# A transformer layer with recurrent branch, attention and squared-ReLU feed-forward

A Trainium2 kernel in Tile, and a series of changes to it. Each change is traced through the code, then its result is given.

The kernel computes one layer on 256 tokens, with every weight chunk streamed through `Stream`: half chunks are loaded, most of them into `wraw`, then split into a high `F32R` part (`whi`) and a low remainder (`wlo`), so that each product is the sum of three partial products formed in PSUM. Ten of the sixteen chunks in each `down` pass use a seven-product scheme that needs sums of weight blocks. `sums_ahead` is a generator that computes some of these sums early, one step per `work_ahead` call, and parks them in the DRAM pool `shelf`; the others are formed in `split_sums`. Tiles rotate through tagged slots, semaphores are derived from recorded accesses, and `keep_in_program_order` additionally pins chosen instructions. Generators in `waiting` interleave side work with the matmul loops.

## The inputs

The reference program's inputs, by name, type and shape:

~~~text
x: float32 [1, 256, 2048]
positions: int32 [1, 256]
norm_mix_pre: float32 [1, 2048]
w_in: float32 [1, 2048, 10752]
conv_w: float32 [1, 4, 2048]
conv_b: float32 [1, 2048]
w_rg_a: float32 [1, 8, 256, 256]
b_rg_a: float32 [1, 2048]
w_rg_x: float32 [1, 8, 256, 256]
b_rg_x: float32 [1, 2048]
lru_lambda: float32 [1, 2048]
attn_sinks: float32 [1, 32]
w_rnn_proj: float32 [1, 2048, 2048]
w_attn_proj: float32 [1, 2048, 2048]
w_out: float32 [1, 2048, 2048]
norm_mix_post: float32 [1, 2048]
norm_mlp_pre: float32 [1, 2048]
w_mlp_up: float32 [1, 2048, 8192]
w_mlp_down: float32 [1, 8192, 2048]
norm_mlp_post: float32 [1, 2048]
~~~

## The kernel

This version passes the check below. Parts that the changes do not touch are left out, as marked.

~~~python
import numpy as np
import concourse.bass as bass
import concourse.tile as tile
from concourse import mybir
from concourse.masks import make_identity
F32 = mybir.dt.float32
F32R = mybir.dt.float32r
I32 = mybir.dt.int32
AF = mybir.ActivationFunctionType
ALU = mybir.AluOpType
AX = mybir.AxisListType
P = 128
D = 2048
S = 256
TB = 2
KT = 16
NH, NKV, HD = 32, 4, 64
DFF = 8192
EPS = 1e-6
NEG = -1e30
TWO_PI = 6.283185307179586476925286766559
WRAW, WHALF, T2, HELD = 4, 6, 8, 4
SEVEN = (2, 3, 4, 6, 7, 8, 9, 10, 12, 13)
SUMMED = (3, 4, 7, 8, 10, 13)
PAIRS = 16
def two_pi_parts():
    parts, lsb, rest = [], 2.0 ** -3, TWO_PI
    for _ in range(7):
        c = float(np.floor(rest / lsb) * lsb)
        parts.append(c)
        rest -= c
        lsb *= 2.0 ** -6
    return parts
class Ordered:
    def __init__(self, engine, pin):
        self.engine, self.pin = engine, pin
    def __getattr__(self, name):
        method = getattr(self.engine, name)
        return lambda *args, **kw: self.pin(method(*args, **kw))
class Stream:
    def __init__(self, nc, pool, chunks, room, room_t, sums, wide, summed):
        self.nc, self.pool, self.chunks, self.room, self.room_t = nc, pool, chunks, room, room_t
        self.sums, self.wide, self.summed = sums, wide, summed
        self.t = {}
        self.raw, self.parts = {}, {}
        self.loaded = self.split = 0
        self.pin = lambda i: i
        self.pin_load = lambda i: i
        self.high_rooms, self.raw_rooms, self.highs = {}, {}, {}
        self.at = 0
    def load_to(self, n):
        while self.loaded < min(n, 2 * len(self.chunks)):
            j = self.loaded
            c = slice(j % 2 * 1024, j % 2 * 1024 + 1024)
            if j in self.raw_rooms:
                t = self.raw_rooms.pop(j)
            elif j < 2 * EXTRA or j // 2 in self.wide:
                if j % 2 == 0:
                    self.place = self.room(j)
                t = self.place[:, c]
            else:
                t = self.pool.tile([P, 1024], F32, tag="wraw", bufs=WRAW, name=f"wraw{j}")
            if j % 2 and j // 2 in self.summed:
                self.nc.sync.dma_start(t[:, 0:512], self.summed[j // 2][:, 1536:2048])
                self.nc.sync.dma_start(t[:, 512:1024], self.chunks[j // 2][:, 1536:2048])
            else:
                self.pin_load(self.nc.sync.dma_start(t, self.chunks[j // 2][:, c]))
            self.raw[j] = t
            self.loaded += 1
    def split_to(self, n):
        while self.split < min(n, 2 * len(self.chunks)):
            j = self.split
            if j // 2 in self.sums:
                self.split_sums(j)
                self.split += 2
                self.next_sums()
                continue
            self.load_to(j + 1)
            self.parts[j] = self.two_parts(self.raw.pop(j), j)
            self.split += 1
    def high_to(self, n):
        for j in range(self.split, n):
            if j in self.highs:
                continue
            self.load_to(j + 1)
            self.highs[j] = self.high(self.raw[j], j)
    def high(self, src, j):
        hi = self.high_rooms.pop(j, None)
        if hi is None:
            hi = self.pool.tile([P, 1024], F32R, tag="whi", bufs=WHALF, name=f"whi{j}")
        self.pin(self.nc.scalar.copy(hi, src))
        return hi
    def two_parts(self, src, j):
        hi = self.highs.pop(j) if j in self.highs else self.high(src, j)
        lo = self.pool.tile([P, 1024], F32R, tag="wlo", bufs=WHALF, name=f"wlo{j}")
        self.last_low = self.pin(self.nc.vector.tensor_tensor(lo, src, hi.bitcast(F32), ALU.subtract))
        return hi, lo
    def next_sums(self):
        i = self.split // 2
        while i < len(self.chunks) and i not in self.sums and i < self.split // 2 + 4:
            i += 1
        if i in self.summed and 2 * i not in self.t:
            t = self.t[2 * i] = self.room_t("t", 2 * i)
            self.nc.sync.dma_start(t, self.summed[i][:, 0:1536])
    def split_sums(self, j):
        self.load_to(j + 2)
        v = Ordered(self.nc.vector, lambda i: self.pin(i))
        a, b = self.raw.pop(j), self.raw.pop(j + 1)
        l, r = slice(0, 512), slice(512, 1024)
        given = j // 2 in self.summed
        t = self.t.pop(j) if given else self.room_t("t", j)
        hi, lo = [self.room_t(part, j) for part in ("thi", "tlo")]
        if not given:
            one, two = t[:, 0:1024], t[:, 1024:1536]
            v.tensor_tensor(one.rearrange("p (a b) -> p a b", a=2), b[:, l].unsqueeze(1).to_broadcast([P, 2, 512]),
                            a.rearrange("p (a b) -> p a b", a=2), ALU.add)
            v.tensor_tensor(b[:, l], t[:, l], a[:, r], ALU.add)
            v.tensor_tensor(two, b[:, l], b[:, r], ALU.add)
        ahi, alo = self.two_parts(a, j)
        bhi, blo = self.two_parts(b, j + 1)
        self.pin(self.nc.scalar.copy(hi, t))
        v.tensor_tensor(lo, t, hi.bitcast(F32), ALU.subtract)
        names = ("T1", "T2", "T3", "T4") if given else ("T1", "T3", "T4", "T2")
        parts = {"B11": (ahi[:, l], alo[:, l]), "B22": (ahi[:, r], alo[:, r]), names[3]: (bhi[:, l], blo[:, l]),
                 "B21": (bhi[:, r], blo[:, r])}
        for i, name in enumerate(names[0:3]):
            c = slice(i * 512, i * 512 + 512)
            parts[name] = hi[:, c], lo[:, c]
        self.parts[j] = parts
    def ahead(self, j):
        self.split_to(j + AHEAD)
        more = sum(i in self.wide for i in range(j // 2 + 1, (j + WHALF + WRAW) // 2 + 1))
        self.load_to(max(2 * EXTRA, j + WHALF) + WRAW + (4 if more > 1 else 0))
    def half(self, run_ahead=True):
        j = self.at
        self.at += 1
        if run_ahead:
            self.ahead(j)
        else:
            self.split_to(j + 1)
        return self.parts.pop(j)
    def seven(self):
        j = self.at
        self.at += 2
        self.ahead(j)
        return self.parts.pop(j)
PRIO = 300
WARM = 7
WARM_ON = 4
AHEAD = 6
HELD_LAST = 5
R2_AT = 2
OPEN, OPEN_ROOMS = 6, 4
WARM_NORM = 6
EXTRA = 5
def layer(tc, x, g_cols, pos_t, pos_row, inv_freq, vecs, sinks, gains, w_kv, w_q, w_xy, w_rg, w_g, w_rp, w_ap, w_out,
# ... lines 157 to 161 left out
    const = enter(tc.tile_pool(name="const", bufs=1))
    wpool = enter(tc.tile_pool(name="w", bufs=2))
    big = enter(tc.tile_pool(name="big", bufs=4))
    ctx_b = ExitStack()
    more = ctx_b.enter_context(tc.tile_pool(name="more", bufs=8, side="right"))
    psa = enter(tc.tile_pool(name="psa", bufs=2, space=bass.MemoryType.PSUM))
    pairs = [psa, psa]
    mm = nc.tensor.matmul
    fix = tc.keep_in_program_order
    def ordered(*args, **kw):
        return fix(mm(*args, **kw))
    chunks = [w_kv[i] for i in range(4)]
    for g in range(NKV):
        chunks += [w_g[16 + 4 * g + i] for i in range(4)]
        chunks += [w_q[4 * g + i] for i in range(4)]
    def xy_chunks(m):
        return [w_xy[4 * m + i] for i in range(4)] + [w_xy[16 + 4 * m + i] for i in range(4)]
    for m in range(4):
        chunks += xy_chunks(m)
        if m < 2:
            chunks += [w_ap[8 * m + i] for i in range(8)]
        if m < 3:
            chunks += [w_rg[m]]
    chunks += [w_g[i] for i in range(4)] + [w_rg[3]] + [w_g[4 + i] for i in range(4)]
    for j in range(4):
        if j < 2:
            chunks += [w_g[8 + 4 * j + i] for i in range(4)]
        chunks += [w_rp[4 * j + i] for i in range(4)]
    chunks += [w_out[i] for i in range(16)]
    sums, apart, summed, ahead_work = set(), set(), {}, []
    shelf = enter(tc.tile_pool(name="shelf", bufs=1, space=bass.MemoryType.DRAM))
    for f in range(2):
        chunks += [w_up[32 * f + i] for i in range(32)]
        for n in range(2):
            sums.update(len(chunks) + i for i in SEVEN)
            if (f, n) == (1, 0):
                apart.update(len(chunks) + i for i in SEVEN if i not in SUMMED)
            for i in SUMMED:
                place = shelf.tile([P, 2048], F32, name=f"sums{f}{n}{i}")
                summed[len(chunks) + i] = place
                ahead_work.append((w_dn[(2 * f + n) * PAIRS + i], place))
            chunks += [w_dn[(2 * f + n) * PAIRS + i] for i in range(PAIRS)]
    def unit(name, dt=F32R, pool=None):
        return (pool or more).tile([P, 4, 2, S], dt, tag="U8", name=name)
    def flat(t):
        return t.rearrange("p a b c -> p (a b c)")
    rooms_t, places_t = [], []
    def room_t(part, j):
        if part == "t":
            if len(places_t) < 2:
                places_t.append(flat(unit(f"t{j}", F32, big))[:, 0:1536])
            places_t.append(places_t.pop(0))
            return places_t[-1]
        return rooms_t[0].tile([P, 1536], F32R, tag=part, bufs=2, name=f"{part}{j}")
    place_sum = []
    def sums_ahead():
        for src, dst in ahead_work:
            a, b = place_sum[0]()
            v = Ordered(nc.vector, lambda i: ws.pin(i))
            l, r = slice(0, 512), slice(512, 1024)
            for t, c in ((a, slice(0, 1024)), (b, slice(1024, 2048))):
                nc.sync.dma_start(t, src[:, c])
            yield
            v.tensor_tensor(a[:, l], b[:, l], a[:, l], ALU.add)
            v.tensor_tensor(b[:, l], b[:, l], a[:, r], ALU.add)
            yield
            v.tensor_tensor(a[:, r], a[:, l], a[:, r], ALU.add)
            v.tensor_tensor(b[:, r], a[:, r], b[:, r], ALU.add)
            yield
            for t, c in ((a, slice(0, 1024)), (b, slice(1024, 2048))):
                nc.sync.dma_start(dst[:, c], t)
            done.append(dst)
            yield
    done = []
    ahead_steps = sums_ahead()
    def work_ahead(whole=False):
        if not place_sum:
            return
        n = len(done)
        if whole and at_work[0] % 4 == 0:
            return
        while True:
            next(ahead_steps, None)
            at_work[0] += 1
            if not whole or len(done) > n or len(done) == len(ahead_work):
                return
    at_work = [0]
    def room_raw(j):
        return flat(unit(f"wraw{j}", F32, more if j < 2 * EXTRA else big))
    ws = Stream(nc, wpool, chunks, room_raw, room_t, sums, apart, summed)
    def units(name):
        return [unit(f"{name}{i}", F32R, big) for i in range(4)]
    def bank(pool, name):
        return pool.tile([P, 512], F32, tag=pool.name, name=name)
    waiting = []
    def pump(n=1):
        for _ in range(n):
            while waiting:
                try:
                    next(waiting[0])
                    break
                except StopIteration:
                    waiting.pop(0)
    def pair(name):
        pool = pairs[0]
        pairs.append(pairs.pop(0))
        return pool.tile([P, 2, 2, S], F32, tag="pair" + pool.name, name=name)
    def a_pair(acts, out, then=None, ps=None, blocks=(0, 1), mm=mm):
        if ps is None:
            ps = pair("ps")
        parts = [(f, half) + ws.half(False) for f in blocks for half in range(2)]
        for i, (f, half, hi, lo) in enumerate(parts):
            for k in range(8):
                kt = half * 8 + k
                mm(ps[:, f].rearrange("p a b -> p (a b)"), hi[:, k * P : k * P + P],
                   acts[kt // 4][:, kt % 4].rearrange("p a b -> p (a b)"), start=kt == 0, stop=False)
            if i % 2:
                pump()
                if i == 1 and rooms_t:
                    work_ahead()
        n = len(parts)
        for i, (f, half, hi, lo) in enumerate(parts):
            for k in range(8):
                kt = half * 8 + k
                mm(ps[:, f, 1, :], lo[:, k * P : k * P + P], acts[kt // 4][:, kt % 4, 0, :], start=False,
                   stop=kt == KT - 1)
            if i < n - 2:
                ws.ahead(ws.at - n + 1 + i)
            if i % 2:
                pump()
        a_sum(ps, out)
        if then:
            then()
        for i in range(2):
            ws.ahead(ws.at - 1 + i)
        work_ahead()
    def a_sum(ps, out):
        ws.pin(nc.scalar.copy(out, ps[:, :, 1, :]))
        ws.pin(nc.vector.tensor_tensor(out, ps[:, :, 0, :], out, ALU.add))
    def b_step(banks, acts, kt, hi, lo, last, tbs=(0, 1), mm=mm):
        a = acts[kt // 4][:, kt % 4]
        first = kt == 0
        nb = len(banks[tbs[0]])
        for tb in tbs:
            t = slice(tb * P, tb * P + P)
            for n in range(nb):
                mm(banks[tb][n], a[:, 0, t], hi[:, n * 512 : n * 512 + 512], start=first, stop=False)
# ... lines 309 to 312 left out
    def pair_banks(name):
        ps = pair(name)
        return [[ps[:, tb].rearrange("p a b -> p (a b)")] for tb in range(TB)]
    def b_pass512(acts, name, banks=None, often=False):
        banks = banks or [[bank(psb, f"{name}{tb}")] for tb in range(TB)]
        for j in range(8):
            hi, lo = ws.half()
            for i in range(2):
                c = slice(i * 512, i * 512 + 512)
                b_step(banks, acts, 2 * j + i, hi[:, c], lo[:, c], 2 * j + i == KT - 1)
            if often or j % 2:
# ... lines 324 to 327 left out
    order = {}
    def transpose_split(nat, dst, tb, q, ps, fix=lambda i: i):
        t = slice(tb * P, tb * P + P)
        for i in range(4):
            k = 4 * q + i
            fix(nc.tensor.transpose(ps[:, i * P : i * P + P], nat[:, k * P : k * P + P], ident))
        p3 = ps.rearrange("p (a b) -> p a b", a=4)
        hi = dst[q][:, :, 0, t]
        i1 = nc.scalar.copy(hi, p3)
        i2 = nc.vector.tensor_tensor(dst[q][:, :, 1, t], p3, hi.bitcast(F32), ALU.subtract)
        order[tb, q] = i1.ins, i2.ins
    ctx1 = ExitStack()
    pa = ctx1.enter_context(tc.tile_pool(name="pa", bufs=1))
    ctx_ps = ExitStack()
    psb = ctx_ps.enter_context(tc.tile_pool(name="psb", bufs=2, space=bass.MemoryType.PSUM))
    psm = ctx_ps.enter_context(tc.tile_pool(name="psm", bufs=2, space=bass.MemoryType.PSUM))
    def t2(name, dt=F32):
        return pa.tile([P, 512], dt, tag="t2", bufs=T2, name=name)
    x_nat = [flat(unit(f"x{tb}", F32)) for tb in range(TB)]
    x_v = x.rearrange("(t p) d -> t p d", p=P)
    def quarter(q):
        return slice(q * 512, q * 512 + 512)
    pin = ws.pin = tc.keep_in_program_order
    eps = const.tile([P, 1], F32, name="eps")
    nc.vector.memset(eps, EPS)
    ones = pa.tile([P, P], F32, name="ones")
    nc.vector.memset(ones, 1.0)
    gcol = const.tile([P, KT], F32, name="gcol")
    pin(nc.scalar.dma_start(gcol, g_cols))
    def load_x(tb, half):
        c = slice(half * 1024, half * 1024 + 1024)
        return pin(nc.sync.dma_start(x_nat[tb][:, c], x_v[tb][:, c]))
    ws.pin_load = pin
    load_x(0, 0)
# ... lines 362 to 366 left out
    ws.load_to(2 * EXTRA + WRAW)
    ws.pin_load = lambda i: i
    ident = const.tile([P, P], F32, name="ident")
    st = const.tile([P, 32], F32, name="st")
    sq = const.tile([P, 4, TB, 4], F32, name="sqs")
    make_identity(nc, ident)
    pin(nc.scalar.activation(st[:, 31:32], eps, AF.Sqrt))
    def rms(tb, k):
        a = st[:, 4 * k + 2 * tb : 4 * k + 2 * tb + 1]
        b = st[:, 4 * k + 2 * tb + 1 : 4 * k + 2 * tb + 2]
        ws.pin(nc.vector.tensor_reduce(a, sq[:, k, tb, :], AX.X, ALU.add))
        i1 = ws.pin(nc.scalar.activation(b, a, AF.Sqrt, bias=eps, scale=1.0 / D))
        i2 = ws.pin(nc.vector.reciprocal(a, b))
        return a
    kv = [[bank(psb, f"kv{tb}")] for tb in range(TB)]
    def dummies(n):
        for i in range(n):
            pin(mm(kv[1][0][:, 0:P], ones, ones, start=True, stop=True))
    hT = units("hT")
    wide_banks = [pair("front") for i in range(2)]
    def front_bank(i):
        return wide_banks[i % 2][:, i // 2].rearrange("p a b -> p (a b)")
    xT = {}
    def square(tb, q, v=False):
        c = quarter(q)
        if v:
            pin(nc.vector.scalar_tensor_tensor(t2("j"), x_nat[tb][:, c], 1.0, x_nat[tb][:, c], ALU.mult, ALU.mult,
                                               accum_out=sq[:, 0, tb, q : q + 1]))
        else:
            pin(nc.scalar.activation(t2("j"), x_nat[tb][:, c], AF.Square, accum_out=sq[:, 0, tb, q : q + 1]))
    def turn(key, ps, tiles):
        xT[key] = ps
        for i, (tb, k) in enumerate(tiles):
            pin(nc.tensor.transpose(ps[:, i * P : i * P + P], x_nat[tb][:, k * P : k * P + P], ident))
    def act(k, part, t=slice(0, S)):
        return hT[k // 4][:, k % 4, part, t]
    def quad(tb, q, low):
        t = slice(tb * P, tb * P + P)
        for i in range(4):
            k = 4 * q + i
            src = xT[tb, q][:, i * P : i * P + P]
            if low:
                pin(nc.vector.scalar_tensor_tensor(act(k, 1, t), src, gcol[:, k : k + 1], act(k, 0, t).bitcast(F32),
                                                   ALU.mult, ALU.subtract))
            else:
                pin(nc.scalar.activation(act(k, 0, t), src, AF.Copy, scale=gcol[:, k : k + 1]))
    def both(j, low):
        for i in range(2):
            k = 2 * j + i
            src = xT[j][:, i * S : i * S + S]
            if low:
                pin(nc.vector.scalar_tensor_tensor(act(k, 1), src, gcol[:, k : k + 1], act(k, 0).bitcast(F32),
                                                   ALU.mult, ALU.subtract))
            else:
                pin(nc.scalar.activation(act(k, 0), src, AF.Copy, scale=gcol[:, k : k + 1]))
    held = []
    def split(n):
        ws.split_to(n)
        while len(held) < n:
            held.append(ws.half(False))
    def kv_hi(j, tb, parts=(0, 1)):
        t = slice(tb * P, tb * P + P)
        high = ws.highs[j] if j in ws.highs else held[j][0]
        for part in parts:
            for i in range(2):
                kt = 2 * j + i
                pin(mm(kv[tb][0], act(kt, part, t), high[:, quarter(i)], start=kt == 0 and part == 0,
                       stop=False))
    def kv_lo(j, tb):
        t = slice(tb * P, tb * P + P)
        for i in range(2):
            kt = 2 * j + i
            pin(mm(kv[tb][0], act(kt, 0, t), held[j][1][:, quarter(i)], start=False, stop=kt == KT - 1))
# ... lines 440 to 498 left out
    pos_i = pa.tile([P, TB], I32, name="pos_i")
    ifr = pa.tile([P, 32], F32, name="ifr")
    sink = pa.tile([P, NH], F32, name="sink")
    vec = pa.tile([P, 8, KT], F32, name="vec")
# ... lines 503 to 507 left out
    mask1 = pa.tile([P, S], F32, name="mask1")
# ... lines 509 to 514 left out
    def small(name, shape, dt=F32):
        return pa.tile(shape, dt, name=name)
# ... lines 517 to 544 left out
    def spread_r():
        pr = bank(psm, "pr")
        for tb in range(TB):
            dg = t2("dg")[:, 0:P]
            nc.vector.tensor_scalar(dg, ident, r0[tb], None, ALU.mult)
            mm(pr[:, tb * P : tb * P + P], ones, dg, start=True, stop=True)
        nc.scalar.copy(r_all, pr[:, 0:S])
# ... lines 552 to 564 left out
    v_sb = pa.tile([P, TB, 256], F32, name="v_sb")
    kT = pa.tile([P, NKV, S], F32, name="kT")
# ... lines 567 to 580 left out
    def attention(g, banks):
        qT = pa.tile([P, 4, S], F32, tag="qT", bufs=2, name=f"qT{g}")
# ... lines 583 to 591 left out
        for tb in range(TB):
# ... lines 593 to 601 left out
            stat = pa.tile([P, 4, 8], F32, tag="stat", bufs=3, name="stat")
# ... lines 603 to 659 left out
    def wide(t):
        return t.rearrange("p (f t) -> p f t", f=2)
    m1 = []
    for g in range(NKV):
        m1.append(pa.tile([P, TB, 512], F32, tag="m1", bufs=4, name=f"m1{g}"))
# ... lines 665 to 700 left out
    GC = 0.044715
    GS = 0.7978845608028654
    def conv(n, xc):
# ... lines 704 to 714 left out
        xs = pa.tile([P, 2, 2, S], F32R, tag="xs", bufs=2, name="xs")
# ... lines 716 to 718 left out
    def gelu(n, th):
        py = t2("py")
        a_pair(hT, wide(py))
        nc.vector.tensor_tensor(wide(py), wide(py), r_all.unsqueeze(1).to_broadcast([P, 2, S]), ALU.mult)
        u = t2("u")
        nc.scalar.activation(u, py, AF.Square)
        nc.vector.scalar_tensor_tensor(u, u, 1.0 / GC, py, ALU.add, ALU.mult)
        nc.scalar.activation(th, u, AF.Tanh, scale=GS * GC)
        nc.vector.scalar_tensor_tensor(th, th, 1.0, py, ALU.add, ALU.mult)
        rnn[n].append(th)
# ... lines 729 to 781 left out
    def recur(m):
        room = flat(unit("xct", F32)).rearrange("p (n c) -> p n c", c=512)
        for i in range(2):
            conv(2 * m + i, room[:, i, :])
        for i in range(2):
            gelu(2 * m + i, room[:, 2 + i, :])
    def attn_proj(g):
        banks = b_pass512(yatt, f"pa{g}", pair_banks("pa"))
        for tb in range(TB):
            m = m1[g][:, tb, :]
            nc.vector.scalar_tensor_tensor(m, m, 1.0, banks[tb], ALU.add, ALU.mult)
    for m in range(4):
        recur(m)
        if m == 0:
            pump(99)
            place_sum.append(lambda: [pa.tile([P, 1024], F32, tag="qT", bufs=2, name="pre") for i in range(2)])
            ctx_ps.close()
            psg = ctx1.enter_context(tc.tile_pool(name="psg", bufs=2, space=bass.MemoryType.PSUM))
            pairs.append(ctx1.enter_context(tc.tile_pool(name="psa2", bufs=1, space=bass.MemoryType.PSUM)))
# ... lines 801 to 805 left out
    def g_rnn(g):
        banks = b_pass512(hT, f"gr{g}", pair_banks("gr"))
        out = []
        for tb in range(TB):
            out.append(t2("g2"))
            nc.scalar.activation(out[tb], banks[tb], AF.Tanh, scale=rhalf[:, tb : tb + 1])
        return out
# ... lines 813 to 854 left out
    pb = ctx2.enter_context(tc.tile_pool(name="pb", bufs=1))
    psb = ctx2.enter_context(tc.tile_pool(name="psb2", bufs=4, space=bass.MemoryType.PSUM))
    away = ctx2.enter_context(tc.tile_pool(name="away", bufs=1, space=bass.MemoryType.DRAM))
    ctx3 = ExitStack()
    po = ctx3.enter_context(tc.tile_pool(name="po", bufs=1))
    x1 = po.tile([P, TB, D], F32, name="x1")
    og = po.tile([P, TB, D], F32, name="og")
    x1_away = away.tile([TB, P, D], F32, name="x1_away")
    acc_away = away.tile([TB, P, D], F32, name="acc_away")
    h2_away = away.tile([2, P, 2048], F32, name="h2_away")
    for tb in range(TB):
        nc.sync.dma_start(x1[:, tb, :], x_v[tb])
    gp = po.tile([P, D], F32, name="gp")
# ... lines 868 to 870 left out
    def u2(name):
        return pb.tile([P, 512], F32, tag="u2", bufs=4, name=name)
# ... lines 873 to 880 left out
        def rest(tb, i):
            c = quarter(i)
            for kt, hi, lo in held:
                b_step({tb: [banks[tb][i]]}, acts, kt, hi[:, c], lo[:, c], kt == n_kt - 1, (tb,), ordered)
                yield
# ... lines 886 to 889 left out
    def prepare():
        for q in range(4):
            c = quarter(q)
            nc.vector.tensor_tensor(gpg2[:, c], gp[:, c], g2[:, c], ALU.mult)
            yield
        for tb in range(TB):
            for q in range(4):
                c = quarter(q)
                nc.vector.tensor_tensor(xg[tb][:, c], x1[:, tb, c], g2[:, c], ALU.mult)
                yield
# ... lines 900 to 902 left out
    def squared(n, tb, i, bank_):
        return nc.scalar.activation(u2("j"), bank_, AF.Square, accum_out=sq[:, 1, tb, 2 * n + i : 2 * n + i + 1])
    def scaled(n, tb, i, bank_):
        c = quarter(2 * n + i)
        return nc.vector.tensor_tensor(h2[tb][:, c], bank_, gpg2[:, c], ALU.mult)
# ... lines 908 to 923 left out
    def root(tb):
        a = st[:, 4 + 2 * tb : 5 + 2 * tb]
        b = st[:, 5 + 2 * tb : 6 + 2 * tb]
        fix(nc.vector.tensor_reduce(a, sq[:, 1, tb, :], AX.X, ALU.add))
        yield
        fix(nc.scalar.activation(b, a, AF.Sqrt, bias=eps, scale=1.0 / D))
        fix(nc.vector.reciprocal(a, b))
        r1.append(a)
        yield
    def normed(tb, q):
        c = quarter(q)
        fix(nc.vector.scalar_tensor_tensor(h2[tb][:, c], h2[tb][:, c], r1[tb], xg[tb][:, c], ALU.mult, ALU.add))
    rooms = {}
    def turn(tb, q):
        for i in range(4):
            k = 4 * q + i
            fix(nc.tensor.transpose(rooms[tb, q][:, i * P : i * P + P], h2[tb][:, k * P : k * P + P], ident))
    def cast(tb, q):
        p3 = rooms[tb, q].rearrange("p (a b) -> p a b", a=4)
        i1 = fix(nc.scalar.copy(h2T[q][:, :, 0, tb * P : tb * P + P], p3))
        order.setdefault((tb, q), [None, None])[0] = i1.ins
    def rest_of(tb, q):
        p3 = rooms[tb, q].rearrange("p (a b) -> p a b", a=4)
        t = slice(tb * P, tb * P + P)
        i2 = fix(nc.vector.tensor_tensor(h2T[q][:, :, 1, t], p3, h2T[q][:, :, 0, t].bitcast(F32), ALU.subtract))
        order[tb, q][1] = i2.ins
    opening = []
    def finish_1(banks, rest):
# ... lines 952 to 991 left out
        next(r)
        fix(scaled(1, 1, 0, banks[1][0]))
        rest_of(0, 3)
        next(r)
        fix(nc.scalar.copy(og[:, 1, quarter(2)], banks[1][0]))
        for q in range(3):
            normed(1, q)
        ws.pin = lambda i: i
        for i in range(2):
            room = flat(unit("upraw", F32))
            for k in range(2):
                ws.raw_rooms[first + OPEN + 2 * i + k] = room[:, k * 1024 : k * 1024 + 1024]
# ... lines 1004 to 1008 left out
    b_pass1024(mixT, KT, "o1", finish_1)
    highs = [ws.highs[j] if j in ws.highs else ws.parts[j][0] for j in opening]
    front = [pair("ps") for i in range(2)]
    def ahead_of(tb, block, half):
        t = slice(tb * P, tb * P + P)
        hi = highs[2 * block + half]
        dst = front[block // 2][:, block % 2, :, t]
        for k in range(8):
            kt = half * 8 + k
            fix(mm(dst, hi[:, k * P : k * P + P], h2T[kt // 4][:, kt % 4, :, t], start=tb == 0 and kt == 0, stop=False))
    for block in range(3):
        ahead_of(0, block, 0)
    for q in range(4):
        if q == 2:
            fix(nc.scalar.copy(og[:, 1, quarter(3)], held_bank[0]))
        rooms[1, q] = bank(psb, "ptr")
        turn(1, q)
        cast(1, q)
        rest_of(1, q)
        if q == 0:
            fix(scaled(1, 1, 1, held_bank[0]))
            normed(1, 3)
        if q < 3:
            ahead_of(0, q, 1)
    for half in range(2):
        for block in range(3):
            ahead_of(1, block, half)
    v, sc = Ordered(nc.vector, fix), Ordered(nc.scalar, fix)
    def residual():
        for tb in range(TB):
            for q in range(4):
# ... lines 1040 to 1042 left out
                v.scalar_tensor_tensor(x1[:, tb, c], og[:, tb, c], r1[tb], x1[:, tb, c], ALU.mult, ALU.add)
                yield
                sc.activation(og[:, tb, c], x1[:, tb, c], AF.Square, accum_out=sq[:, 2, tb, q : q + 1])
                sc.dma_start(x1_away[tb][:, c], x1[:, tb, c])
        for tb in range(TB):
            yield
            mean = st[:, 8 + 2 * tb : 9 + 2 * tb]
            v.tensor_reduce(mean, sq[:, 2, tb, :], AX.X, ALU.add)
            v.tensor_scalar(mean, mean, 1.0 / D, EPS, ALU.mult, ALU.add)
            v.tensor_scalar(st[:, 16 + tb : 17 + tb], mean, mean, EPS, ALU.mult, ALU.mult)
    waiting.append(residual())
    ws.pin = fix
    parts = [ws.half(False) for j in range(OPEN)]
    ws.high_to(ws.at + 4)
    pump(4)
    u_first = u2("u")
    for i, (hi, lo) in enumerate(parts):
        block, half = divmod(i, 2)
        for k in range(8):
            kt = half * 8 + k
            ordered(front[block // 2][:, block % 2, 1, :], lo[:, k * P : k * P + P], h2T[kt // 4][:, kt % 4, 0, :],
                    start=False, stop=kt == KT - 1)
        if i == 3:
# ... lines 1066 to 1070 left out
    def plain(name, dt=F32R):
        return rooms_t[0].tile([P, 4, 2, S], dt, tag="plain", bufs=(PAIRS - len(SEVEN)) // 2, name=name)
    def evacuate(p, u, dst):
        v.scalar_tensor_tensor(u, u, 0.0, u, ALU.max, ALU.mult)
        if p not in SEVEN:
            sc.copy(dst[:, :, 0, :], wide(u))
            v.tensor_tensor(dst[:, :, 1, :], wide(u), dst[:, :, 0, :].bitcast(F32), ALU.subtract)
            return
        e = u2("e")
# ... lines 1080 to 1082 left out
        v.tensor_tensor(e4[:, 3], e4[:, 2], u4[:, 3], ALU.add)
        for to, of in ((dst[:, :, 0:3], u4[:, 1:4]), (dst[:, :, 3:7], e4)):
            sc.copy(to[:, 0], of)
            v.tensor_tensor(to[:, 1], of, to[:, 0].bitcast(F32), ALU.subtract)
    def product(b, a, w, begun, tail=False):
        for i, (x, y) in enumerate(((0, 0), (0, 1), (1, 0))):
            ordered(b, a[x], w[y], start=not begun and i == 0, stop=tail and i == 2)
    LEFT = {"P1": (0, "B11"), "Q3": (6, "B22"), "P2": (2, "B21"), "P6": (5, "T2"), "Q4": (1, "T4"), "Q5": (4, "T1"),
            "N7": (3, "T3")}
    PLACE = {(0, 0): "Q4", (0, 1): "Cs", (1, 0): "P2", (1, 1): "Q3"}
    def down(f, n, uT, held, order, finish, early):
        two = [pair(f"s{i}") for i in range(2)]
        banks = {name: two[i // 2][:, i % 2].rearrange("p a b -> p (a b)")
                 for i, name in enumerate(("P1", "P6", "Q5", "N7"))}
        banks.update((name, bank(psb, f"d{name}")) for name in ("P2", "Q3", "Q4", "Cs"))
        begun = set()
        def step(p, parts, names):
            for name in names:
                at, n2 = name
                b = PLACE[name]
                for i, (hi, lo) in enumerate(parts):
                    t = slice(at * P, at * P + P)
                    c = quarter(n2)
                    a = uT[p][:, i]
                    product(banks[b], (a[:, 0, t], a[:, 1, t]), (hi[:, c], lo[:, c]), b in begun,
                            p == PAIRS - 1 and i == 1)
                    begun.add(b)
        ready = {}
        for p in range(PAIRS - held):
            if p in SEVEN:
                parts = ws.seven()
                for name, (i, w) in LEFT.items():
                    product(banks[name], (uT[p][:, 0, i], uT[p][:, 1, i]), parts[w], name in begun,
                            p == SEVEN[-1] and name in ("P1", "P6", "Q5", "N7"))
                    begun.add(name)
            else:
                for i in range(2):
                    hi, lo = ws.half()
                    for name in order:
                        at, n2 = name
                        b = PLACE[name]
                        t, c = slice(at * P, at * P + P), quarter(n2)
                        a = uT[p][:, i]
                        product(banks[b], (a[:, 0, t], a[:, 1, t]), (hi[:, c], lo[:, c]), b in begun)
                        begun.add(b)
            if p > 1:
                pump()
        parts = [[ws.half(False) for i in range(2)] for p in range(held)]
        for name in ((1, 0), (0, 0), (1, 1), (0, 1)):
            ready[name] = u2("t")
        x = ready[0, 0]
        sc.copy(ready[1, 0], banks["P1"])
        v.tensor_tensor(x, banks["P6"], ready[1, 0], ALU.add)
        v.tensor_tensor(ready[1, 1], banks["Q5"], x, ALU.subtract)
        v.tensor_tensor(x, x, banks["N7"], ALU.subtract)
        v.tensor_tensor(ready[0, 1], ready[1, 1], banks["N7"], ALU.add)
        early(ready)
        ws.split_to(ws.at + 2)
        for name in order:
            for i in range(held):
                step(PAIRS - held + i, parts[i], (name,))
            finish(name, banks[PLACE[name]], ready[name])
        ws.ahead(ws.at - 1)
    for f in range(2):
        uT = {}
        rooms = {}
        full = []
        def then(p, u):
            full.append((p, u))
            if f == 0 and p < R2_AT:
                return
            if f == 0 and p == R2_AT:
                pump(99)
                ctx3.close()
                ctx_b.close()
                rooms_t.append(ctx2.enter_context(tc.tile_pool(name="pc", bufs=1, reuse_waits="tile")))
                place_sum.append(lambda: [rooms_t[0].tile([P, 1536], F32, tag=part, bufs=2, name="pre")[:, 0:1024]
                                          for part in ("thi", "tlo")])
            for q, u in full[:2]:
                if q in SEVEN:
                    uT[q] = rooms_t[0].tile([P, 2, 7, P], F32R, tag="seven", bufs=len(SEVEN), name=f"seven{f}{q}")
                else:
                    i = sum(k not in SEVEN for k in range(q))
                    if i // 2 not in rooms:
                        rooms[i // 2] = plain(f"uT{f}{i // 2}")
                    uT[q] = rooms[i // 2][:, 2 * (i % 2) : 2 * (i % 2) + 2]
                evacuate(q, u, uT[q])
            del full[:2]
        for p in range(PAIRS):
            if f == 0 and p == 0:
                then(0, u_first)
                continue
            u = u2("u")
            if f == 0 and p == 1:
                a_pair(h2T, wide(u), lambda: then(p, u), front[1], (1,), ordered)
            else:
                a_pair(h2T, wide(u), lambda: then(p, u), mm=ordered)
            if f == 0 and p == 6:
                for k in range(2):
                    nc.sync.dma_start(h2_away[k], flat(h2T[2 + k]).bitcast(F32))
        work_ahead(True)
        place_sum_now = place_sum.pop()
        order = [(1, 1), (1, 0), (0, 0), (0, 1)]
        if f == 0:
            for n in range(2):
                def finish(name, b, t):
                    tb, i = name
                    c = quarter(2 * n + i)
                    v.tensor_tensor(t, b, t, ALU.add)
                    sc.dma_start(acc_away[tb][:, c], t)
                def again(ready):
                    if n == 1:
                        places_t.clear()
                        for k in range(2):
                            h2T[2 + k] = unit(f"h2again{k}", F32R, big)
                            for half in range(2):
                                c = slice(half * 1024, half * 1024 + 1024)
                                nc.sync.dma_start(flat(h2T[2 + k]).bitcast(F32)[:, c], h2_away[k][:, c])
                down(f, n, uT, 2, order, finish, again)
            place_sum.append(place_sum_now)
            continue
        def back(t, src):
            for half in range(2):
                c = slice(half * 1024, half * 1024 + 1024)
                fix(nc.sync.dma_start(t[:, c], src[:, c]))
                yield
        def back_acc(n):
            acc.append(unit(f"acc{n}", F32, big).rearrange("p a b c -> p (a b c)").rearrange("p (t d) -> p t d", t=TB))
            for tb in range(TB):
                fix(nc.sync.dma_start(acc[n][:, tb], acc_away[tb][:, n * 1024 : n * 1024 + 1024]))
                yield
        def back_x1():
            g = [u2("g") for k in range(2)]
            for k in range(2):
                fix(nc.sync.dma_start(g[k], gains[3][quarter(k)].partition_broadcast(P)))
            yield
            for tb in range(TB):
                for k in range(2):
                    yield
                    c = quarter(k)
                    v.tensor_tensor(acc[0][:, tb, c], acc[0][:, tb, c], g[k], ALU.mult)
            for tb in range(TB):
                x1.append(flat(plain(f"x1{tb}", F32)))
                yield from back(x1[tb], x1_away[tb])
        acc = []
        waiting.append(back_acc(0))
        g3 = []
        def early(ready):
            for (tb, i), t in ready.items():
                v.tensor_tensor(t, t, acc[n][:, tb, quarter(i)], ALU.add)
            if n == 0:
                return
            g = wpool.tile([P, 1024], F32, tag="wraw", bufs=WRAW, name="g3")
            nc.sync.dma_start(g, gains[3][1024:2048].partition_broadcast(P))
            g3.append(g)
        def away_with(tb, q):
            c = quarter(q)
            g = acc[0][:, tb, c] if q < 2 else last[tb, q - 2]
            v.scalar_tensor_tensor(x1[tb][:, c], g, r3[tb], x1[tb][:, c], ALU.mult, ALU.add)
            (nc.scalar if q % 2 else nc.sync).dma_start(o_v[tb][:, c], x1[tb][:, c])
        def finish(name, b, t):
            tb, i = name
# ... lines 1245 to 1247 left out
            if n == 0:
                sc.activation(t, a, AF.Square, accum_out=sq[:, 3, tb, q : q + 1])
                return
            if not spare:
                spare.append(flat(unit("spare", F32, big)))
            sc.activation(spare[0][:, quarter(q)], a, AF.Square, accum_out=sq[:, 3, tb, q : q + 1])
            v.tensor_tensor(t, a, g3[0][:, quarter(i)], ALU.mult)
            last[tb, i] = t
            if i == 1:
                r, root = [st[:, 12 + 2 * tb + k : 13 + 2 * tb + k] for k in range(2)]
                v.tensor_reduce(r, sq[:, 3, tb, :], AX.X, ALU.add)
                sc.activation(root, r, AF.Sqrt, bias=st[:, 16 + tb : 17 + tb], scale=1.0 / D)
                if tb:
                    away_with(0, 3)
                v.reciprocal(r, root)
                r3.append(r)
            for q in [(), (0,), (1, 2), (0, 1, 2, 3)][2 * tb + i]:
                away_with(tb if i else 0, q)
        n = 0
        down(f, n, uT, 2, order, finish, early)
# ... lines 1268 to 1276 left out
def lay_out(inp):
    def a_type(w):
        k, n = w.shape
        return np.ascontiguousarray(w.reshape(KT, P, n // P, P).transpose(2, 1, 0, 3)).reshape(n // P, P, 2048)
    def b_type(w, cols):
        k, n = w.shape
        per = 2048 // cols
        t = w.reshape(k // (per * P), per, P, n // cols, cols).transpose(3, 0, 2, 1, 4)
        return np.ascontiguousarray(t).reshape(-1, P, 2048)
    def per_channel(v):
        return v.reshape(KT, P).T
    g = lambda name: np.asarray(inp[name])[0]
    w_in = g("w_in")
    xr, yr, q, kv, gg = np.split(w_in, (2048, 4096, 6144, 6656), axis=1)
    rg = np.stack([g("w_rg_a"), g("w_rg_x")])
    rg = rg.reshape(2, 4, 2, 2, P, 256).transpose(1, 4, 2, 0, 3, 5)
# ... lines 1293 to 1296 left out
    def down(w):
        t = b_type(w, 1024).reshape(2, PAIRS, P, 4, 512)
        for i in SEVEN:
            t[:, i] = t[:, i][:, :, [0, 3, 1, 2]]
        return t.reshape(-1, P, 2048)
# ... lines 1302 to 1322 left out
def kernel(**inputs):
    import concourse.bacc as bacc
    from concourse.bass_utils import run_bass_kernel_spmd
    arrays = {f"in_{n}": np.ascontiguousarray(a) for n, a in lay_out(inputs).items()}
    nc = bacc.Bacc("TRN2", target_bir_lowering=False, num_devices=1, dynamic_dma_scratch_size=1024)
    args = [nc.dram_tensor(n, a.shape, mybir.dt.from_np(a.dtype), kind="ExternalInput").ap()
            for n, a in arrays.items()]
    args.append(nc.dram_tensor("out_0", (S, D), F32, kind="ExternalOutput").ap())
    with tile.TileContext(nc) as tc:
        layer(tc, *args)
    r = run_bass_kernel_spmd(nc, [arrays], core_ids=[0])
    return r.results[0]["out_0"].reshape(1, S, D)
~~~

## The check

Each version is built for the chip and then run in the instruction-level simulator with its race detector on. The run must end, and the outputs must be finite and agree with the reference within bounds. A version can fail by a data race (a PSUM bank conflict among them), a semaphore race, a deadlock, NaN or inf, wrong values, a read of memory that it has not written, or a refusal by the build. The simulator fills memory that was never written with NaN and refuses most reads of bytes that still belong to an earlier tile. Tile gives a tile its slot at its first write; tiles of one tag take their slots in the order in which the code first writes them, while other ready work may be reordered; a deadlock over slots is found when the kernel is built.

## Change 1, to the kernel above

~~~diff
--- before.py
+++ after.py
@@ -210,17 +210,19 @@
         if part == "t":
             if len(places_t) < 2:
                 places_t.append(flat(unit(f"t{j}", F32, big))[:, 0:1536])
-            places_t.append(places_t.pop(0))
+            else:
+                places_t.append(places_t.pop(0))
             return places_t[-1]
         return rooms_t[0].tile([P, 1536], F32R, tag=part, bufs=2, name=f"{part}{j}")
     place_sum = []
     def sums_ahead():
+        v = Ordered(nc.vector, fix)
+        l, r = slice(0, 512), slice(512, 1024)
         for src, dst in ahead_work:
             a, b = place_sum[0]()
-            v = Ordered(nc.vector, lambda i: ws.pin(i))
-            l, r = slice(0, 512), slice(512, 1024)
             for t, c in ((a, slice(0, 1024)), (b, slice(1024, 2048))):
-                nc.sync.dma_start(t, src[:, c])
+                nc.gpsimd.dma_start(t, src[:, c])
+            yield
             yield
             v.tensor_tensor(a[:, l], b[:, l], a[:, l], ALU.add)
             v.tensor_tensor(b[:, l], b[:, l], a[:, r], ALU.add)
~~~

The change makes `room_t` alternate the two `t` places from the second call, issues the `sums_ahead` loads from `nc.gpsimd`, pins its adds with `fix`, and adds one `yield`. Two things are to be checked: whether `at_work[0] % 4 == 0` in `work_ahead` holds only when no item of `sums_ahead` is half done, and whether each `summed` place is fully written before `next_sums` or `load_to` reads it.

An item of `sums_ahead` now passes five `yield` lines, while `work_ahead` tests `at_work[0] % 4`. The 24 items were laid out for 96 steps: the up passes supply 27 and 32, `work_ahead(True)` one, and the remaining 36 fall to the `pa` room of tag `qT`. Thirty-six steps are now seven items and the eighth's loads, so its two `pre` tiles keep both slots. The places also come up short, with 20 of 24 stored, but the build stops before a run could show that.

`psa` and `psb2` fill all eight PSUM banks, so `ctx1`, which holds `psg` and `pa`, is closed by then. `pb` and `po` need `pa`'s bytes, which wait for the eighth item's adds. Those are issued after `R2_AT`, pinned by `fix` behind `normed` and `scaled(1, 1, 0, banks[1][0])`, which need the "o1" banks. All four `psb2` slots belong to the first output pass, whose readers `squared` and `scaled` need `pb` and `po`. The circle is closed, and six `whi` and four `wraw` slots fill up behind it.

Verdict: it deadlocks.

Result: the version deadlocked.

~~~text
DeadlockException: Deadlock detected!
Tile o100_6642 (needed by I-6652, InstMatmult from kernel.py::310) is waiting for a slot of tag 'psb2' of pool 'psb2' (bufs=4); all of that tag's slots are held by o000_6311, o001_6312, o010_6313, o011_6314.
Tile whi262_6664 (needed by I-6665, InstTensorCopy from kernel.py::91) is waiting for a slot of tag 'whi' of pool 'w' (bufs=6); all of that tag's slots are held by whi256_6534, whi257_6614, whi258_6618, whi259_6622, whi260_6626, whi261_6646.
Tile wraw266_6668 (needed by I-6669, InstDMACopy from kernel.py::67) is waiting for a slot of tag 'wraw' of pool 'w' (bufs=4); all of that tag's slots are held by wraw262_6632, wraw263_6634, wraw264_6636, wraw265_6650.
If the tiles on a line above must be live at the same time, raise bufs= for their tag or give some of them another tag.
[cut]
~~~

## Change 2, to the kernel above

~~~diff
--- before.py
+++ after.py
@@ -96,19 +96,19 @@
         self.last_low = self.pin(self.nc.vector.tensor_tensor(lo, src, hi.bitcast(F32), ALU.subtract))
         return hi, lo
     def next_sums(self):
-        i = self.split // 2
-        while i < len(self.chunks) and i not in self.sums and i < self.split // 2 + 4:
-            i += 1
-        if i in self.summed and 2 * i not in self.t:
-            t = self.t[2 * i] = self.room_t("t", 2 * i)
-            self.nc.sync.dma_start(t, self.summed[i][:, 0:1536])
+        after = sorted(i for i in self.sums if self.split // 2 <= i < self.sums_end)[0:2]
+        for i in after:
+            if i not in self.t:
+                self.t[i] = self.room_t("t", i)
+                if i in self.summed:
+                    self.nc.gpsimd.dma_start(self.t[i], self.summed[i][:, 0:1536])
     def split_sums(self, j):
         self.load_to(j + 2)
         v = Ordered(self.nc.vector, lambda i: self.pin(i))
         a, b = self.raw.pop(j), self.raw.pop(j + 1)
         l, r = slice(0, 512), slice(512, 1024)
         given = j // 2 in self.summed
-        t = self.t.pop(j) if given else self.room_t("t", j)
+        t = self.t.pop(j // 2)
         hi, lo = [self.room_t(part, j) for part in ("thi", "tlo")]
         if not given:
             one, two = t[:, 0:1024], t[:, 1024:1536]
@@ -188,10 +188,11 @@
             chunks += [w_g[8 + 4 * j + i] for i in range(4)]
         chunks += [w_rp[4 * j + i] for i in range(4)]
     chunks += [w_out[i] for i in range(16)]
-    sums, apart, summed, ahead_work = set(), set(), {}, []
+    sums, apart, summed, ahead_work, downs = set(), set(), {}, [], []
     shelf = enter(tc.tile_pool(name="shelf", bufs=1, space=bass.MemoryType.DRAM))
     for f in range(2):
         chunks += [w_up[32 * f + i] for i in range(32)]
+        downs.append(len(chunks))
         for n in range(2):
             sums.update(len(chunks) + i for i in SEVEN)
             if (f, n) == (1, 0):
@@ -210,26 +211,27 @@
         if part == "t":
             if len(places_t) < 2:
                 places_t.append(flat(unit(f"t{j}", F32, big))[:, 0:1536])
-            places_t.append(places_t.pop(0))
+            else:
+                places_t.append(places_t.pop(0))
             return places_t[-1]
         return rooms_t[0].tile([P, 1536], F32R, tag=part, bufs=2, name=f"{part}{j}")
     place_sum = []
     def sums_ahead():
+        v = Ordered(nc.vector, fix)
+        l, r = slice(0, 512), slice(512, 1024)
         for src, dst in ahead_work:
             a, b = place_sum[0]()
-            v = Ordered(nc.vector, lambda i: ws.pin(i))
-            l, r = slice(0, 512), slice(512, 1024)
             for t, c in ((a, slice(0, 1024)), (b, slice(1024, 2048))):
-                nc.sync.dma_start(t, src[:, c])
+                nc.gpsimd.dma_start(t, src[:, c])
+            yield
             yield
             v.tensor_tensor(a[:, l], b[:, l], a[:, l], ALU.add)
             v.tensor_tensor(b[:, l], b[:, l], a[:, r], ALU.add)
             yield
             v.tensor_tensor(a[:, r], a[:, l], a[:, r], ALU.add)
             v.tensor_tensor(b[:, r], a[:, r], b[:, r], ALU.add)
-            yield
             for t, c in ((a, slice(0, 1024)), (b, slice(1024, 2048))):
-                nc.sync.dma_start(dst[:, c], t)
+                nc.gpsimd.dma_start(dst[:, c], t)
             done.append(dst)
             yield
     done = []
@@ -1149,6 +1151,9 @@
         full = []
         def then(p, u):
             full.append((p, u))
+            if p == PAIRS - 1:
+                ws.sums_end = downs[f] + 2 * PAIRS
+                ws.next_sums()
             if f == 0 and p < R2_AT:
                 return
             if f == 0 and p == R2_AT:
@@ -1179,7 +1184,7 @@
                 a_pair(h2T, wide(u), lambda: then(p, u), mm=ordered)
             if f == 0 and p == 6:
                 for k in range(2):
-                    nc.sync.dma_start(h2_away[k], flat(h2T[2 + k]).bitcast(F32))
+                    nc.gpsimd.dma_start(h2_away[k], flat(h2T[2 + k]).bitcast(F32))
         work_ahead(True)
         place_sum_now = place_sum.pop()
         order = [(1, 1), (1, 0), (0, 0), (0, 1)]
@@ -1189,7 +1194,7 @@
                     tb, i = name
                     c = quarter(2 * n + i)
                     v.tensor_tensor(t, b, t, ALU.add)
-                    sc.dma_start(acc_away[tb][:, c], t)
+                    nc.gpsimd.dma_start(acc_away[tb][:, c], t)
                 def again(ready):
                     if n == 1:
                         places_t.clear()
@@ -1197,7 +1202,7 @@
                             h2T[2 + k] = unit(f"h2again{k}", F32R, big)
                             for half in range(2):
                                 c = slice(half * 1024, half * 1024 + 1024)
-                                nc.sync.dma_start(flat(h2T[2 + k]).bitcast(F32)[:, c], h2_away[k][:, c])
+                                nc.gpsimd.dma_start(flat(h2T[2 + k]).bitcast(F32)[:, c], h2_away[k][:, c])
                 down(f, n, uT, 2, order, finish, again)
             place_sum.append(place_sum_now)
             continue
~~~

The change reserves `t` places two sums chunks ahead within `sums_end`, rearranges the steps of `sums_ahead`, and moves several transfers to `nc.gpsimd`. Two things are to be checked: whether `sums_end` is set and each chunk's entry in `self.t` exists before `split_sums` pops it, and whether the alternating `places_t` tiles get their `big` slots and are refilled without a cyclic wait.

`then` sets `ws.sums_end` and calls `ws.next_sums()` at `p == PAIRS - 1`. There `ws.at` is `2 * downs[f]`, and the `ws.ahead` calls before `then()` split only to `ws.at + 4`, which ends with chunk `downs[f] + 1`. The first sums chunk, `downs[f] + 2`, is split by the calls after `then()`. Every `split_sums` call is followed by `next_sums`, which tops `self.t` up to two entries, so each pop finds its key.

`room_t` returns first place, second, first, second, so two live entries never share a tile. A refill comes after the copy and subtraction that read the old sums. The `big` slots come free with the matmuls of `p` 15, written before `then()`. `sums_end` keeps reservations inside the two passes, so `places_t.clear()` meets no open entry.

`sums_ahead` still has four `yield` lines, with the stores and `done.append(dst)` in step four, so items end on the same calls as before. The moved transfers have recorded dependencies on either queue, and none waits on later work.

Verdict: it passes the check.

Result: the version passed the check.

## Change 3, to the kernel above

~~~diff
--- before.py
+++ after.py
@@ -1189,7 +1189,7 @@
                     tb, i = name
                     c = quarter(2 * n + i)
                     v.tensor_tensor(t, b, t, ALU.add)
-                    sc.dma_start(acc_away[tb][:, c], t)
+                    nc.gpsimd.dma_start(acc_away[tb][:, c], t)
                 def again(ready):
                     if n == 1:
                         places_t.clear()
@@ -1197,7 +1197,7 @@
                             h2T[2 + k] = unit(f"h2again{k}", F32R, big)
                             for half in range(2):
                                 c = slice(half * 1024, half * 1024 + 1024)
-                                nc.sync.dma_start(flat(h2T[2 + k]).bitcast(F32)[:, c], h2_away[k][:, c])
+                                nc.gpsimd.dma_start(flat(h2T[2 + k]).bitcast(F32)[:, c], h2_away[k][:, c])
                 down(f, n, uT, 2, order, finish, again)
             place_sum.append(place_sum_now)
             continue
~~~

The change issues the `acc_away` stores and the `h2again` reloads from `nc.gpsimd` instead of the pinned scalar queue and `nc.sync`. Two things are to be checked: whether each unpinned `acc_away` store reads its `u2` tile before that slot is reused and lands before `back_acc` reads it, and whether the `h2again` tiles can take their `big` slots without a cyclic wait.

Each store reads a `t` that `v.tensor_tensor(t, b, t, ALU.add)` has just written. One `down` pass uses four such tiles, all four slots of `u2`. The next writer, `sc.copy(ready[1, 0], banks["P1"])` or, after the second pass, the copy in `a_sum`, takes a slot once a store has completed, and that store needs nothing after its own add. Two passes of four names write eight quarters, and each load in `back_acc` reads two of them from the same DRAM tile. Its wait is on completion: the Trainium skill's page "DMA: Bandwidth & Descriptors" says only the full increment means the data has landed.

`again` acts at `n == 1`, after the loop in `down` has called `ws.seven()` for `p` 13, the last of `SEVEN`. The reads of both `t` tiles are therefore already written. `next_sums` looks up to four chunks past `split // 2`, at two of `w_dn` and three of `w_up`, none in `sums`. Both `big` slots thus depend on earlier work alone. `h2_away` was stored at `p == 6`, and both sides of each reload are `F32`, so `nc.gpsimd` copies them plainly.

Verdict: it passes the check.

Result: the version passed the check.

## Change 4, on top of change 2

~~~diff
--- before.py
+++ after.py
@@ -217,21 +217,21 @@
         return rooms_t[0].tile([P, 1536], F32R, tag=part, bufs=2, name=f"{part}{j}")
     place_sum = []
     def sums_ahead():
-        v = Ordered(nc.vector, fix)
-        l, r = slice(0, 512), slice(512, 1024)
         for src, dst in ahead_work:
             a, b = place_sum[0]()
+            v = Ordered(nc.vector, lambda i: ws.pin(i))
+            l, r = slice(0, 512), slice(512, 1024)
             for t, c in ((a, slice(0, 1024)), (b, slice(1024, 2048))):
-                nc.gpsimd.dma_start(t, src[:, c])
-            yield
+                nc.sync.dma_start(t, src[:, c])
             yield
             v.tensor_tensor(a[:, l], b[:, l], a[:, l], ALU.add)
             v.tensor_tensor(b[:, l], b[:, l], a[:, r], ALU.add)
             yield
             v.tensor_tensor(a[:, r], a[:, l], a[:, r], ALU.add)
             v.tensor_tensor(b[:, r], a[:, r], b[:, r], ALU.add)
+            yield
             for t, c in ((a, slice(0, 1024)), (b, slice(1024, 2048))):
-                nc.gpsimd.dma_start(dst[:, c], t)
+                nc.sync.dma_start(dst[:, c], t)
             done.append(dst)
             yield
     done = []
~~~

The change returns `sums_ahead` to `nc.sync` transfers, `ws.pin` ordering and a `yield` before the stores, keeping the new `next_sums` and `room_t`. Two things are to be checked: whether the `nc.sync` stores to `dst` can wait on the adds without a cycle through the weight loads, and whether each item still takes the four steps that `at_work[0] % 4` assumes.

Weight loads pass through `ws.pin_load`, set to `lambda i: i` after the opening loads, or are bare `nc.sync` calls, as the transfers of `sums_ahead` are. Neither kind is held to program order, so a weight load without a `wraw` slot does not hold a store back. A store waits for adds written one step earlier. Those adds wait for the item's loads and, through `ws.pin`, for vector work written before them, whose weights were requested before that. Every wait points to earlier code, so no circle forms.

The steps are loads, two adds, two adds, and stores with `done.append(dst)`: four `yield` lines. The version it starts from also has four, so items end on the same calls. The 24 items take 96 steps: 36 in the `pa` room, 27 after `R2_AT`, one from `work_ahead(True)`, 32 in the second up pass. At 64 sixteen items are stored, and the first two `down` passes read twelve. At 96 all are stored. Each `nc.gpsimd` load in `next_sums` waits for the completion of the `nc.sync` stores to its place.

Verdict: it passes the check.

Result: the version passed the check.

## Change 5, on top of change 2

~~~diff
--- before.py
+++ after.py
@@ -230,8 +230,9 @@
             yield
             v.tensor_tensor(a[:, r], a[:, l], a[:, r], ALU.add)
             v.tensor_tensor(b[:, r], a[:, r], b[:, r], ALU.add)
+            yield
             for t, c in ((a, slice(0, 1024)), (b, slice(1024, 2048))):
-                nc.gpsimd.dma_start(dst[:, c], t)
+                nc.sync.dma_start(dst[:, c], t)
             done.append(dst)
             yield
     done = []
~~~

The change adds a `yield` before the stores in `sums_ahead` and issues those stores from `nc.sync` instead of `nc.gpsimd`. Two things are to be checked: whether `work_ahead(True)` leaves no item half done in the `thi` and `tlo` slots when `place_sum` is popped, and whether all `summed` places that a `down` pass reads are written by then.

`sums_ahead` now yields five times per item, and `work_ahead(True)` is called after 63 steps: 36 in the `pa` room and 27 after `R2_AT`. Since 63 % 4 is 3, it runs on to 65 and finishes item thirteen. The second call comes at 97 and ends item twenty at 100. Neither pop leaves `thi` or `tlo` half used. The first two `down` passes read twelve places of thirteen stored. The last two need the other twelve, and four of these are never stored: a second fault, which this build stops too early to show.

The build stops earlier, at the `pa` room. Its 36 steps are seven items plus the loads of the eighth, whose `pre` tiles keep both `qT` slots. `psa` and `psb2` take all eight PSUM banks, so `ctx1` with `pa` is closed, and `pb` and `po` need those bytes. The eighth item's adds follow `R2_AT`, pinned by `fix` behind `normed` of the "o1" pass. That pass waits for `psb2`, whose four slots hold the first output pass. Its readers `squared` and `scaled` need `pb` and `po`, so nothing moves; six `whi` and four `wraw` slots stay full.

Verdict: it deadlocks.

Result: the version deadlocked.

~~~text
DeadlockException: Deadlock detected!
Tile o100_6642 (needed by I-6652, InstMatmult from kernel.py::311) is waiting for a slot of tag 'psb2' of pool 'psb2' (bufs=4); all of that tag's slots are held by o000_6311, o001_6312, o010_6313, o011_6314.
Tile whi262_6664 (needed by I-6665, InstTensorCopy from kernel.py::91) is waiting for a slot of tag 'whi' of pool 'w' (bufs=6); all of that tag's slots are held by whi256_6534, whi257_6614, whi258_6618, whi259_6622, whi260_6626, whi261_6646.
Tile wraw266_6668 (needed by I-6669, InstDMACopy from kernel.py::67) is waiting for a slot of tag 'wraw' of pool 'w' (bufs=4); all of that tag's slots are held by wraw262_6632, wraw263_6634, wraw264_6636, wraw265_6650.
If the tiles on a line above must be live at the same time, raise bufs= for their tag or give some of them another tag.
[cut]
~~~

## Change 6, on top of change 2

~~~diff
--- before.py
+++ after.py
@@ -1194,7 +1194,7 @@
                     tb, i = name
                     c = quarter(2 * n + i)
                     v.tensor_tensor(t, b, t, ALU.add)
-                    nc.gpsimd.dma_start(acc_away[tb][:, c], t)
+                    sc.dma_start(acc_away[tb][:, c], t)
                 def again(ready):
                     if n == 1:
                         places_t.clear()
@@ -1202,7 +1202,7 @@
                             h2T[2 + k] = unit(f"h2again{k}", F32R, big)
                             for half in range(2):
                                 c = slice(half * 1024, half * 1024 + 1024)
-                                nc.gpsimd.dma_start(flat(h2T[2 + k]).bitcast(F32)[:, c], h2_away[k][:, c])
+                                nc.sync.dma_start(flat(h2T[2 + k]).bitcast(F32)[:, c], h2_away[k][:, c])
                 down(f, n, uT, 2, order, finish, again)
             place_sum.append(place_sum_now)
             continue
~~~

The change moves the `acc_away` stores back to the pinned scalar queue and the `h2again` reloads back to `nc.sync`. Two things are to be checked: whether the `h2again` loads on `nc.sync` can wait for the `places_t` slots in `big` without blocking weight loads those slots' release depends on, and whether the pinned `acc_away` stores free their `u2` tiles without a cyclic wait.

`again` makes the two `h2again` units at `n == 1`, after `places_t.clear()`. The loop in `down` has by then called `ws.seven()` for `p` 13, the last of `SEVEN`, so the copies and subtractions that read both `t` tiles are written, and `sums_end` leaves no reservation open. Their raw weights were requested by earlier `load_to` calls. The reloads are unpinned, as weight loads are by then, so a reload waiting for a `big` slot holds back no load that the slot's release needs. The slots come free by earlier work only.

`sc` is `Ordered(nc.scalar, fix)`. Each `sc.dma_start` follows `v.tensor_tensor(t, b, t, ALU.add)`, which needs the finished bank of that name, and the matmuls of that bank are written before `finish`. The four `t` tiles fill the four `u2` slots. The next claimant is `sc.copy(ready[1, 0], banks["P1"])` of the following pass or, after the second pass, the copy in `a_sum`, later in the same pinned order. Its slot needs a store to complete, and no store depends on that copy. The waits run in one direction.

Verdict: it passes the check.

Result: the version passed the check.
